# A change to a kernel

A Trainium2 kernel in Tile. Each change is traced through the code before it is run; then its result is given, and at the end why.

## The inputs

From the reference program:

~~~python
D_MODEL = 2048
BATCH = 1
SEQ = 512
DEPTH = 2
D_FOURIER = D_MODEL // 2
FOURIER_GROUPS = 8
FOURIER_GROUP_DIM = D_FOURIER // FOURIER_GROUPS
V_HEAD_DIM = 128
D_ATTN = D_MODEL // 2
N_HEADS = D_ATTN // V_HEAD_DIM
QK_NOPE_DIM = 128
QK_ROPE_DIM = 64
QK_HEAD_DIM = QK_NOPE_DIM + QK_ROPE_DIM
Q_LORA_RANK = D_MODEL // 4
KV_LORA_RANK = D_MODEL // 8
D_MIX = D_FOURIER + D_ATTN
IN_SPLITS = (D_FOURIER, D_FOURIER, Q_LORA_RANK, KV_LORA_RANK, QK_ROPE_DIM, D_ATTN)
D_IN = sum(IN_SPLITS)
ROPE_THETA = 10000.0
Q_BLOCK = 128
NORM_EPS = 1e-6
DEEPNORM_ALPHA = (2 * DEPTH) ** 0.25
DEEPNORM_BETA = (8 * DEPTH) ** -0.25
kernel_name = "hybrid_fnet_mla_deepnorm_adaln"
_drawn_inputs = setup_inputs
def setup_inputs(seed: int = 0) -> dict:
    key = jax.random.key(seed)
    ks = jax.random.split(key, 16)
    f32 = jnp.float32
    x = jax.random.normal(ks[0], (BATCH, SEQ, D_MODEL), f32)
    c = jax.random.normal(ks[1], (BATCH, D_MODEL), f32)
    offs = jax.random.randint(ks[2], (BATCH, 1), 0, SEQ, dtype=jnp.int32)
    positions = (jnp.arange(SEQ, dtype=jnp.int32)[None, :] + offs).astype(jnp.int32)
    w_ada = jax.random.normal(ks[3], (DEPTH, D_MODEL, 3 * D_MODEL), f32) * D_MODEL ** -0.5
    b_ada = 0.02 * jax.random.normal(ks[4], (DEPTH, 3 * D_MODEL), f32)
    w_in = jax.random.normal(ks[5], (DEPTH, D_MODEL, D_IN), f32) * D_MODEL ** -0.5
    q_norm = 1.0 + 0.02 * jax.random.normal(ks[6], (DEPTH, Q_LORA_RANK), f32)
    w_q_b = jax.random.normal(ks[7], (DEPTH, Q_LORA_RANK, N_HEADS * QK_HEAD_DIM), f32) * Q_LORA_RANK ** -0.5
    kv_norm = 1.0 + 0.02 * jax.random.normal(ks[8], (DEPTH, KV_LORA_RANK), f32)
    w_kv_b = jax.random.normal(ks[9], (DEPTH, KV_LORA_RANK, N_HEADS * (QK_NOPE_DIM + V_HEAD_DIM)), f32) * KV_LORA_RANK ** -0.5
    w_fmix = jax.random.normal(ks[10], (DEPTH, FOURIER_GROUPS, FOURIER_GROUP_DIM, FOURIER_GROUP_DIM), f32) * FOURIER_GROUP_DIM ** -0.5
    w_out = jax.random.normal(ks[11], (DEPTH, D_MIX, D_MODEL), f32) * (D_MIX ** -0.5 * DEEPNORM_BETA)
    ln_g = 1.0 + 0.02 * jax.random.normal(ks[12], (DEPTH, D_MODEL), f32)
    ln_b = 0.02 * jax.random.normal(ks[13], (DEPTH, D_MODEL), f32)
    return {"x": x, "c": c, "positions": positions, "w_ada": w_ada, "b_ada": b_ada,
            "w_in": w_in, "q_norm": q_norm, "w_q_b": w_q_b, "kv_norm": kv_norm,
            "w_kv_b": w_kv_b, "w_fmix": w_fmix, "w_out": w_out, "ln_g": ln_g, "ln_b": ln_b}
def setup_inputs(seed=0):
    import zlib
    import numpy as np
    out = dict(_drawn_inputs(seed))
    spreads = {}
    factors = {'b_ada': 7.037, 'q_norm': 8.0, 'w_q_b': 4.681, 'kv_norm': 8.0}
    for name, (base, spread) in spreads.items():
        noise = np.random.default_rng([zlib.crc32(name.encode()), seed]).standard_normal(out[name].shape)
        drawn = base * np.exp(spread * noise) if base else spread * noise
        out[name] = __import__('jax').numpy.asarray(drawn.astype(out[name].dtype))
    for name, factor in factors.items():
        out[name] = (out[name] * factor).astype(out[name].dtype)
    return out
~~~

## The kernel

This version passes the check below. Parts that the changes do not touch are left out, as marked.

~~~python
import math
from contextlib import ExitStack
import concourse.bass as bass
import concourse.tile as tile
from concourse import mybir
from concourse.masks import make_identity
from concourse._compat import with_exitstack
F32 = mybir.dt.float32
F32R = mybir.dt.float32r
I32 = mybir.dt.int32
AF = mybir.ActivationFunctionType
ALU = mybir.AluOpType
AX = mybir.AxisListType
PSUM = bass.MemoryType.PSUM
DRAM = bass.MemoryType.DRAM
P = 128
S = 512
D = 2048
NT = S // P
NK = D // P
H = 8
G = 8
DEPTH = 2
DIN = 3904
U0, Z0, CQ0, CKV0, ZA0 = 0, 1024, 2048, 2560, 2880
EPS = 1e-6
ALPHA = (2 * DEPTH) ** 0.25
SCALE = 1.0 / math.sqrt(192)
TWO_PI = 2.0 * math.pi
# ... lines 30 to 32 left out
MAGIC = 12582912.0
class Unit:
    def __init__(self, load, conv):
        self.load_fn, self.conv_fn = load, conv
        self.raw = self.out = None
    def load(self):
        if self.raw is None:
            self.raw = self.load_fn()
    def conv(self):
        if self.out is None:
            self.load()
            self.out = self.conv_fn(self.raw)
class Stream:
    def __init__(self, ahead_raw, ahead):
        self.units, self.ar, self.ac, self.pos = [], ahead_raw, ahead, 0
        self.limit = None
    def ahead(self, raw, conv):
        self.ar, self.ac = raw, conv
    def add(self, u):
        self.units.append(u)
    def next(self):
        self.start(1)
        self.pos += 1
        return self.units[self.pos - 1].out
    def start(self, extra=0):
        i, n = self.pos, len(self.units) if self.limit is None else self.limit
        for j in range(i, min(n, i + extra + self.ac)):
            self.units[j].conv()
        for j in range(i, min(n, i + extra + self.ar)):
            self.units[j].load()
@with_exitstack
def trunk_kernel(ctx: ExitStack, tc: tile.TileContext, x, c, positions, w_ada, b_ada, w_in, q_norm,
                 w_q_b, kv_norm, w_kv_b, w_fmix, w_out, ln_g, ln_b, dft, chan, invf, odds, out):
    nc = tc.nc
    SZ = [1, 2, 3, 4, 6]
    LEADS = [0.5, 0.6, 0.7, 0.5, 0.5]
    ZP, ZL, AP, CP, G0, G1 = 0.3, 0.5, 1.2, 2.3, 0.8, 1.6
    DL0, DLY = 2, 3
    KO = 2
    NE, HA = 5, 2
    ROWS, LR = [0, 2, 1, 3], 600
    FW, UAH, UA0, YS = 2, 6, 4, 4
    XE, RN0, PL, WL = 8, 2, 1, 2
    V, A, GP, PE, SP = nc.vector, nc.scalar, nc.gpsimd, nc.tensor, nc.sync
    const = ctx.enter_context(tc.tile_pool(name="const", bufs=1))
    wrp = ctx.enter_context(tc.tile_pool(name="wrp", bufs=3))
    acp = ctx.enter_context(tc.tile_pool(name="acp", bufs=2))
    bp = ctx.enter_context(tc.tile_pool(name="bp", bufs=35))
    adp = ctx.enter_context(tc.tile_pool(name="adp", bufs=6))
    t2p = ctx.enter_context(tc.tile_pool(name="t2p", bufs=9))
    smp = ctx.enter_context(tc.tile_pool(name="smp", bufs=4))
    psa = ctx.enter_context(tc.tile_pool(name="psa", bufs=4, space=PSUM))
    psm = ctx.enter_context(tc.tile_pool(name="psm", bufs=4, space=PSUM))
    drp = ctx.enter_context(tc.tile_pool(name="drp", bufs=1, space=DRAM))
    uid = [0]
    def nm(s):
        uid[0] += 1
        return f"{s}{uid[0]}"
    def big(shape, dt=F32R):
        return bp.tile(shape, dt, tag="b", name=nm("b"))
    def wraw(shape):
        return wrp.tile(shape, F32, tag="wr", name=nm("wr"))
    def t2(shape, dt=F32):
        return t2p.tile(shape, dt, tag="t2", name=nm("t2"))
    def sm(n, tag):
        return smp.tile([P, n], F32, tag=tag, name=nm(tag), bufs=4 if tag in ('mx', 'ssum') else 2)
    def pa():
        return psa.tile([P, 512], F32, tag="pa", name=nm("pa"))
    def pm():
        return psm.tile([P, 512], F32, tag="pm", name=nm("pm"))
    def f(ap):
        return ap.bitcast(F32)
    def split(hi, lo, src):
        A.copy(hi, src)
        V.tensor_tensor(lo, src, f(hi), op=ALU.subtract)
    def mm3(o, lh, ll, rh, rl, first, last):
        PE.matmul(o, lh, rh, start=first, stop=False)
        PE.matmul(o, lh, rl, start=False, stop=False)
        PE.matmul(o, ll, rh, start=False, stop=last)
    ct = const.tile([P, NK], F32, name="ct")
    vec = t2([108, P])
    posi = const.tile([P, NT], I32, name="posi")
    invt = const.tile([P, 32], F32, name="invt")
# ... lines 116 to 122 left out
    for tb in range(NT):
        t = [big([P, 1024], F32) for _ in range(2)]
        for j in range(2):
            SP.dma_start(t[j], x[0, tb * P:(tb + 1) * P, j * 1024:(j + 1) * 1024])
            if small:
                SP.dma_start(*small.pop(0))
        xt.append(t)
    ident = const.tile([P, P], F32, name="ident")
    make_identity(nc, ident)
    odd = const.tile([1, 258], F32R, name="odd")
    GP.dma_start(odd, odds)
    identr = const.tile([P, P], F32R, name="identr")
    V.tensor_copy(identr, ident)
    mhalf = const.tile([P, 4], F32, name="mhalf")
    V.memset(mhalf, -0.5)
    cact = const.tile([P, NK], F32, name="cact")
    A.activation(cact, ct, AF.Silu)
    def rsqrt_eps(dst, src, n, tag, mul=1.0):
        t = sm(n, tag + "_v")
        V.tensor_scalar(t, src, mul, EPS, op0=ALU.mult, op1=ALU.add)
        GP.tensor_tensor(dst, t, mhalf[:, :n], op=ALU.pow)
    pv = pm()
    PE.transpose(out=pv[:, :108], in_=vec, identity=ident[:108, :108])
    vecT = const.tile([P, 108], F32, name="vecT")
    V.tensor_copy(vecT, pv[:, :108])
    for l in range(DEPTH):
        V.tensor_scalar(vecT[:, 48 * l + 16:48 * l + 32], vecT[:, 48 * l + 16:48 * l + 32], 1.0, None, op0=ALU.add)
    xs = drp.tile([S, D], F32, name="xs")
    szd = drp.tile([2 * H, P, S], F32, name="szd")
    gated = drp.tile([DEPTH, D], F32, name="gated")
    modT = [const.tile([P, 48], F32, name=f"modT{l}") for l in range(DEPTH)]
    def ada_load(l, r, nr, pieces):
        w, o = sum(n for _, n in pieces), 0
        if l == 0 and pieces[0][0] < SZ[0] * P:
            t = big([P, nr, w], F32)
        else:
            t = adp.tile([P, nr, w], F32, tag="ada", name=nm("ada"))
        for c0, n in pieces:
            (GP if l == 1 and c0 >= 32 * P else SP).dma_start(t[:, :, o:o + n],
                         w_ada[l].rearrange("(p r) c -> p r c", p=P)[:, r:r + nr, c0:c0 + n])
            o += n
        return t
    def ada_finish(l, red, c0, n, parts):
        m, b = (t.rearrange("p (a k) -> p a k", k=16)[:, c0 // 16:c0 // 16 + parts, c0 % 16:c0 % 16 + n]
                for t in (modT[l], vecT[:, 48 * l:48 * l + 48]))
        V.tensor_tensor(m, red.rearrange("p (a k) -> p a k", a=parts), b, op=ALU.add)
    def ada_tiles(l, pieces):
        nr = 1024 // sum(n for _, n in pieces)
        t = []
        for r0 in range(0, NK, nr):
            if r0 == 12:
                st.units[0].load()
            t.append(ada_load(l, r0, nr, pieces))
        return t
    late, gates_done = [], []
    def ada(l, pieces, cols, tiles=None):
# ... lines 179 to 181 left out
        acc = acp.tile([P, 1024], F32, tag="acc", name=nm("acc"))[:, :two * w].rearrange("p (a n) -> p a n", a=two)
        for r0 in range(0, NK, nr):
            t = tiles[r0 // nr] if tiles else ada_load(l, r0, nr, pieces)
            for r in range(r0, r0 + nr):
# ... lines 186 to 213 left out
        yield
    def finish_late(steps=None):
        for e in list(late):
            if steps is not None:
                e[0] -= steps
            if steps is None or e[0] <= 0:
                late.remove(e)
                e[1]()
    def pairs(k0, nk):
        return [(k, min(2, k0 + nk - k)) for k in range(k0, k0 + nk, 2)]
    STEPS = [(sum(SZ[:i]), n) for i, n in enumerate(SZ)]
    def first_blocks(k, nk):
        return ([(k * P, nk * P), (D + k * P, nk * P)],
                (k, nk, 2))
    def chunks(nk):
        return [min(4, nk - i) for i in range(0, nk, 4)]
    def background():
        for k0, nk in STEPS[1:]:
            for n in chunks(nk):
                yield from ada(0, *first_blocks(k0, n))
                k0 += n
        for l, lo, hi in ((0, 32, 48), (1, 0, 32), (1, 32, 48)):
            for c0 in range(lo, hi, 8):
                if (l, c0) == (1, 32):
                    yield True
                yield from ada(l, [(c0 * P, 1024)], (c0, 8, 1))
    bg = background()
    stop = [False]
    credit = [0.0]
    def bg_step(n):
        finish_late(1)
        credit[0] += n
        while credit[0] >= 0.999:
            credit[0] -= 1.0
            if not stop[0]:
                stop[0] = next(bg, False)
    def ln_stats(stats, tag):
        mv = sm(2, tag + "_mv")
        V.bn_aggr(mv, stats)
        rstd = sm(1, tag + "_rstd")
        rsqrt_eps(rstd, mv[:, 1:2], 1, tag)
        return mv, rstd
    def bns():
        return smp.tile([P, 4, 6], F32, tag="bns", name=nm("bns"))
    def normalise(t, sums=None):
        nmr, nmean = sm(1, 'nmr'), sm(1, 'nmean')
        if sums is not None:
            acc, rstd = sm(2, 'lnacc'), sm(1, 'ln_rstd')
            def junk():
                return adp.tile([P, 1024], F32, tag="ada", name=nm("junk"))
# ... lines 264 to 275 left out
        V.tensor_tensor(nmr, nmean, rstd, op=ALU.mult)
        for j in range(2):
            A.activation(t[j], t[j], AF.Identity, scale=rstd, bias=nmr)
    def transposed(xh, k):
        ps = pm()
        for tb in range(NT):
            PE.transpose(out=ps[:, tb * P:(tb + 1) * P],
                         in_=xh[tb][k // 8][:, (k % 8) * P:(k % 8) * P + P], identity=ident)
        return ps
    def make_h(l, src, k):
        t = t2([P, S])
        A.activation(t, src, AF.Identity, scale=modT[l][:, 16 + k:17 + k], bias=modT[l][:, k:k + 1])
        hk = big([P, 2, S])
        split(hk[:, 0], hk[:, 1], t)
        return hk
    for tb in range(NT):
        normalise(xt[tb])
    def dense(src, row0, col0, n, nr=2):
        def load():
            t = wraw([P, nr, n])
            SP.dma_start(t, src[row0:row0 + nr * P, col0:col0 + n].rearrange("(r p) c -> p r c", p=P))
            return t
        def conv(t):
            h, l = big([P, nr, n]), big([P, nr, n])
            split(h, l, t)
            return h, l
        return Unit(load, conv)
    orow = const.tile([P, NK], F32, name="orow")
    xacc = [None]
    def fold_unit(src, k, act=None):
        def load():
            t = wraw([P, 1024])
            SP.dma_start(t, src[k * P:(k + 1) * P, U0:U0 + 1024])
            return t
        def conv(t):
            if act is not None:
                h[k] = act(k)
            w, hi, lo = big([P, 1024], F32), big([P, 1024]), big([P, 1024])
            c = t.rearrange("p (g c) -> p g c", c=P)
            e = w[:, 0:512].rearrange("p (g c) -> p g c", c=64)
            V.tensor_tensor(e[:, :, 1:64], c[:, :, 1:64], c[:, :, 127:64:-1], op=ALU.add)
            V.tensor_tensor(w[:, 520:1024].rearrange("p (g c) -> p g c", c=63), c[:, :, 1:64], c[:, :, 127:64:-1],
                            op=ALU.subtract)
            A.copy(e[:, :, 0], c[:, :, 0])
            A.copy(w[:, 512:520], c[:, :, 64])
            split(hi, lo, w)
            r = orow[:, k:k + 1]
            if k == 0:
                xacc[0] = acp.tile([P, 1024], F32, tag="acc", name=nm("xacc"))
                V.tensor_scalar(xacc[0][:, :520], w[:, :520], r, None, op0=ALU.mult)
            else:
                V.scalar_tensor_tensor(out=xacc[0][:, :520], in0=w[:, :520], scalar=r, in1=xacc[0][:, :520],
                                       op0=ALU.mult, op1=ALU.add)
            return hi, lo
        return Unit(load, conv)
    def gcol(l, i):
        return vecT[:, 96 + 4 * l + i:97 + 4 * l + i]
    def kcol(l, i):
        return vecT[:, 104 + 2 * l + i:105 + 2 * l + i]
    def scaled(hi, lo, src, g):
        A.activation(hi, src, AF.Copy, scale=g)
        V.scalar_tensor_tensor(out=lo, in0=src, scalar=g, in1=f(hi), op0=ALU.mult, op1=ALU.subtract)
    def wq_unit(l, h0, nh, off, n):
        def load():
            t = wraw([P, 4, nh, n])
            for k in range(4):
                SP.dma_start(t[:, k], w_q_b[l, k * P:(k + 1) * P, :].rearrange(
                    "p (h c) -> p h c", c=192)[:, h0:h0 + nh, off:off + n])
            return t.rearrange("p k h c -> p k (h c)")
        def conv(t):
            s = [big([P, 2, 2, nh * n]) for _ in range(2)]
            for k in range(4):
                scaled(s[k // 2][:, 0, k % 2], s[k // 2][:, 1, k % 2], t[:, k], gcol(l, k))
            return lambda a, k: s[k // 2][:, a, k % 2]
        return Unit(load, conv)
    def wkv_unit(l, h0):
        def load():
            t = wraw([P, 2, 512])
            SP.dma_start(t, w_kv_b[l, :, h0 * 256:h0 * 256 + 512].rearrange("(k p) c -> p k c", p=P))
            return t
        def conv(t):
            s = [big([P, 2, 512]) for _ in range(2)]
            for k in range(2):
                scaled(s[k][:, 0], s[k][:, 1], t[:, k], kcol(l, k))
            return lambda a, k: s[k][:, a].rearrange("p (h s c) -> p h s c", h=2, s=2)
        return Unit(load, conv)
    st = Stream(4, 2)
    ends = []
    CQ, CKV = (CQ0, 512), (CKV0, 320)
    ZF = [(Z0, 512), (Z0 + 512, 512)]
    ZA = [(ZA0, 512), (ZA0 + 512, 512)]
    FIRST = [CQ, CKV] + ZF + ZA
    LAST = [CQ, CKV] + ZA + ZF
    def add_groups(src, groups):
        for c0, n in groups:
            for k2 in range(8):
                st.add(dense(src, k2 * 256, c0, n))
    for l in range(DEPTH):
        if l == 0:
            for k0, nk in STEPS:
                for g in FIRST if k0 + nk < NK else LAST:
                    for k, n in pairs(k0, nk):
                        st.add(dense(w_in[l], k * P, *g, n))
            for k in range(NK):
                st.add(fold_unit(w_in[l], k, lambda k: first_eo(k)))
            for k in range(2):
                st.add(wq_unit(l, 4 * k, 4, 128, 64))
        else:
            add_groups(w_in[l], [ZA[0], ZF[0]])
            for k in range(NK):
                st.add(fold_unit(w_in[l], k))
            add_groups(w_in[l], [ZF[1], CQ, CKV])
            for k2 in range(8):
                if k2 in (0, 4):
                    st.add(wq_unit(l, k2, 4, 128, 64))
                st.add(dense(w_in[l], k2 * 256, *ZA[1]))
        for h0 in range(0, H, 2):
            st.add(wkv_unit(l, h0))
            st.add(wq_unit(l, h0, 2, 0, 128))
        add_groups(w_out[l], [(c0, 512) for c0 in range(0, D, 512)])
        ends.append(len(st.units))
    def tm_half(banks, w, act, k0, n, first, last, tbs=range(NT)):
        wh, wl = w
        nr = wh.shape[1]
        for tb in tbs:
            ts = slice(tb * P, (tb + 1) * P)
            for i in range(nr):
                a = act[k0 + i]
                mm3(banks[tb][:, :n], a[:, 0, ts], a[:, 1, ts], wh[:, i], wl[:, i],
                    first and i == 0, last and i == nr - 1)
    def fm_half(banks, w, act, k0, first, last):
        wh, wl = w
        nr = wh.shape[1]
        for j in range(4):
            js = slice(j * P, (j + 1) * P)
            for i in range(nr):
                a = act[k0 + i]
                mm3(banks[j], wh[:, i, js], wl[:, i, js], a[:, 0], a[:, 1],
                    first and i == 0, last and i == nr - 1)
    def folded_constants(l):
        def keep(shape, dt=F32R):
            n[0] += 1
            if n[0] <= (6 if l else 4):
                return adp.tile(shape, dt, tag="ada", name=nm("fc"))
            return big(shape, dt)
        n = [0]
        cw, nq, dt = [[None, None], [None, None]], [], []
        cc = big([P, 2, P], F32)
        GP.dma_start(cc, chan.rearrange("a p c -> p a c"))
        wf = big([P, G, P], F32)
        SP.dma_start(wf, w_fmix[l].rearrange("g m d -> m g d"))
        for hf in range(2):
            for a in range(3):
                lhs = big([P, P], F32)
                if a < 2:
                    for d in range(2):
                        V.tensor_copy(lhs[:, d * 64:d * 64 + 64], cc[:, a, 0:64])
                else:
                    V.tensor_copy(lhs, cc[:, 0, 64:65].broadcast_to([P, P]))
                ps = pm()
                PE.matmul(ps, lhs, wf[:, hf * 4:hf * 4 + 4].rearrange("p g d -> p (g d)"), start=True, stop=True)
                t = keep([P, 2, 512])
                if a < 2:
                    GP.memset(f(t), 0.0)
                    for d in range(2):
                        rs = slice(d * 64, d * 64 + 64)
                        o, i = (x.rearrange("p (g e c) -> p g e c", e=2, c=P)[:, :, d] for x in (t[rs, 0], ps[rs]))
                        A.copy(o, i)
                        V.tensor_tensor(t[rs, 1].rearrange("p (g e c) -> p g e c", e=2, c=P)[:, :, d], i, f(o),
                                        op=ALU.subtract)
                    cw[a][hf] = t
                else:
                    for g in range(4):
                        cs, m = slice(g * P, g * P + P), ident[:, 120 + hf * 4 + g:121 + hf * 4 + g]
                        scaled(t[:, 0, cs], t[:, 1, cs], ps[:, cs], m)
                    nq.append(t)
        for k in range(2):
            t = keep([P, 2, S])
            for a in range(2):
                GP.dma_start(t[:, a], dft[a, k * P:(k + 1) * P, :])
            dt.append(t)
        return cw, nq, dt
    def rotary_tables():
        posf = const.tile([P, NT], F32, name="posf")
        V.tensor_copy(posf, posi)
        sin_t = const.tile([P, NT, 32], F32, name="sin_t")
        cos_t = const.tile([P, NT, 32], F32, name="cos_t")
# ... lines 463 to 467 left out
        V.tensor_scalar(turns, turns, MAGIC, None, op0=ALU.subtract)
# ... lines 469 to 473 left out
        V.tensor_tensor(cos_t, cos_t, cos_t, op=ALU.mult)
# ... lines 475 to 477 left out
    def make_xT(k0, k1):
        for k in range(k0, k1, 2):
            if k0 == 0:
                t = adp.tile([P, 2, S], F32, tag="ada", name=nm("xT"))
            else:
                t = big([P, 2, S], F32)
            for i in range(2):
                A.copy(t[:, i], transposed(xt, k + i))
            xT.append(t)
    pieces0, cols0 = first_blocks(0, SZ[0])
    make_xT(0, 2)
    tiles0 = ada_tiles(0, pieces0)
    st.units[0].conv()
    st.units[1].load()
    make_xT(2, XE)
    for _ in ada(0, pieces0, cols0, tiles0):
        pass
    st.units[1].conv()
    finish_late()
    h = [None] * NK
    for k in range(SZ[0]):
        h[k] = make_h(0, xT[k // 2][:, k % 2], k)
    st.start()
    make_xT(XE, NK)
    def first_eo(k):
        t, v = t2([P, S]), t2([P, S])
        A.activation(t, xT[k // 2][:, k % 2], AF.Identity, scale=modT[0][:, 16 + k:17 + k], bias=modT[0][:, k:k + 1])
        V.tensor_tensor(v[:, 0:256], t[:, 0:256], t[:, 256:512], op=ALU.add)
        V.tensor_tensor(v[:, 256:512], t[:, 0:256], t[:, 256:512], op=ALU.subtract)
        A.copy(orow[:, k:k + 1], v[:, 256:257])
        hk = big([P, 2, S])
        split(hk[:, 0], hk[:, 1], v)
        return hk
    def pair_h(p, k):
        ps = pm()
        t, v = t2([P, 2, 2, P]), t2([P, 2, 2, P])
        for i in range(2):
# ... lines 515 to 533 left out
    cw = dt = xh = None
    hold = [None]
    early = []
    for l in range(DEPTH):
        sums = {}
        def tm_group(g, work=lambda: None, ada=0):
            banks = [pa() for _ in range(NT)]
            for k2 in range(8):
                tm_half(banks, st.next(), h, k2 * 2, g[1], k2 == 0, k2 == 7)
                bg_step(ada)
                if k2 < 7:
                    work()
            return banks
        def first_group():
            banks = [pa() for _ in range(4)]
            def part(w, k0, p, last):
                wh, wl = w
                for j in range(4):
                    js = slice(j * P, (j + 1) * P)
                    o = banks[j].rearrange("p (x b t) -> p x b t", x=2, b=2)[:, :, p]
                    for i in range(2):
                        ah, al = (h[k0 + i][:, a].rearrange("p (x b t) -> p x b t", x=2, b=2)[:, :, p]
                                  for a in range(2))
                        mm3(o, wh[:, i, js], wl[:, i, js], ah, al, p == 0 and k0 + i == 0, last and i == 1)
            for k2 in range(NE):
                part(early[k2], k2 * 2, 0, False)
# ... lines 560 to 565 left out
            for k2 in range(NE, 8):
                fm_half(banks, st.next(), h, k2 * 2, False, k2 == 7)
            return banks
        def fm_group(work=lambda: None, ada=0):
            banks = [pa() for _ in range(4)]
            for k2 in range(8):
                fm_half(banks, st.next(), h, k2 * 2, k2 == 0, k2 == 7)
                bg_step(ada)
                if k2 < 7:
                    work()
            return banks
        yf = []
        def u_pass():
            e, o, b = [pa(), pa()], [pa(), pa()], [pm(), pm()]
            for k in range(NK):
                wh, wl = st.next()
                for p in range(2):
                    es, os_ = slice(p * P, p * P + P), slice(256 + p * P, 256 + p * P + P)
                    for bank, ts, cs in ((e[p], es, slice(256, 520)), (b[p], es, slice(0, 256)),
                                         (o[p], os_, slice(520, 1024))):
                        mm3(bank[:, :cs.stop - cs.start], h[k][:, 0, ts], h[k][:, 1, ts], wh[:, cs], wl[:, cs],
                            k == 0, k == NK - 1)
            un = big([P, 2, 2, 2, P])
            GP.memset(f(un), 0.0)
            ue, uo = [], []
            for p in range(2):
                t = big([P, 2, 512])
                split(t[:, 0, 256:512], t[:, 1, 256:512], e[p][:, 0:256])
                split(un[:, 0, p, 0, 120:128], un[:, 0, p, 1, 120:128], e[p][:, 256:264])
                ue.append(t)
            for p in range(2):
                t = big([P, 2, 8, 64])
                split(t[:, 0, :, 1:64], t[:, 1, :, 1:64], o[p][:, :504].rearrange("p (g c) -> p g c", c=63))
                for a in range(2):
                    V.memset(f(t[:, a, :, 0]), 0.0)
                uo.append(t.rearrange("p a g c -> p a (g c)"))
            for p in range(2):
                split(ue[p][:, 0, 0:256], ue[p][:, 1, 0:256], b[p][:, 0:256])
            onesr = t2([P, P], F32R)
            V.memset(f(onesr), 1.0)
            xa = big([P, 1024])
            xl = big([P, 1024])
            split(xa[:, :520], xl[:, :520], xacc[0][:, :520])
            xr = big([1, 2, 512])
            for c0, c1 in ((0, 256), (256, 520)):
                ps = pm()
                PE.matmul(ps[:, :c1 - c0], onesr, xa[:, c0:c1], start=True, stop=False)
                PE.matmul(ps[:, :c1 - c0], onesr, xl[:, c0:c1], start=False, stop=True)
                split(xr[0:1, 0, c0:c0 + 256], xr[0:1, 1, c0:c0 + 256], ps[0:1, 0:256])
                if c1 == 520:
                    split(un[0:1, 1, 0, 0, 120:128], un[0:1, 1, 0, 1, 120:128], ps[0:1, 256:264])
            return ue, uo, un, xr
        def fourier_folded(u):
            ue, uo, un, xr = u
            def cosines(dst, kk, rr, n):
                ps = pm()
                for k in range(2):
                    mm3(ps[:, 0:258], kk[k][0], kk[k][1], dt[k][:, 0, 0:258], dt[k][:, 1, 0:258], k == 0, False)
                for a in range(2):
                    PE.matmul(ps[:, 0:258], rr[a], odd, start=False, stop=a == 1)
                split(dst[:, 0, 0:n], dst[:, 1, 0:n], ps[:, 0:n])
            an = big([P, 2, S])
            cosines(an, [(un[:, 0, k, 0], un[:, 0, k, 1]) for k in range(2)], [un[0:1, 1, 0, a] for a in range(2)], 258)
            yield
            for b in range(4):
                bs = slice(b * P, b * P + P)
                at = big([P, 2, S])
                cosines(at, [(ue[k][:, 0, bs], ue[k][:, 1, bs]) for k in range(2)], [xr[0:1, a, bs] for a in range(2)], 257)
                ps = pm()
                for k in range(2):
                    mm3(ps[:, 0:256], uo[k][:, 0, bs], uo[k][:, 1, bs], dt[k][:, 0, 256:512], dt[k][:, 1, 256:512],
                        k == 0, k == 1)
                split(at[:, 0, 257:512], at[:, 1, 257:512], ps[:, 1:256])
                yield
                yf.append(big([P, 2, S], F32))
                for i in range(2):
                    g = 2 * b + i
                    y = yf[-1][:, i]
                    gs = slice((g % 4) * P, (g % 4) * P + P)
                    c, s_, n = cw[0][g // 4], cw[1][g // 4], nq[g // 4]
                    pp, pq = pm(), pm()
                    mm3(pp[:, 0:258], c[:, 0, gs], c[:, 1, gs], at[:, 0, 0:258], at[:, 1, 0:258], True, False)
                    mm3(pp[:, 0:258], n[:, 0, gs], n[:, 1, gs], an[:, 0, 0:258], an[:, 1, 0:258], False, True)
                    mm3(pq[:, 0:256], s_[:, 0, gs], s_[:, 1, gs], at[:, 0, 256:512], at[:, 1, 256:512], True, True)
                    ev = t2([P, 258])
                    A.copy(ev, pp[:, 0:258])
                    V.tensor_tensor(y[:, 1:256], ev[:, 1:256], pq[:, 1:256], op=ALU.subtract)
                    V.tensor_tensor(y[:, 257:512], ev[:, 1:256], pq[:, 1:256], op=ALU.add)
                    V.tensor_copy(y[:, 0:257:256], ev[:, 0:257:256])
                    yield
        def gates():
            for j in range(8):
                sz = t2([P, S])
                SP.dma_start(sz, szd[H + j])
                yj = yf[j // 2][:, j % 2]
                V.tensor_tensor(yj, yj, sz, op=ALU.mult)
                yield
        def unfolded(banks, dst):
            for j in range(4):
                t, z = t2([P, S]), t2([P, S])
                A.copy(t, banks[j])
                V.tensor_tensor(z[:, 0:256], t[:, 0:256], t[:, 256:512], op=ALU.add)
                V.tensor_tensor(z[:, 256:512], t[:, 0:256], t[:, 256:512], op=ALU.subtract)
                A.activation(z, z, AF.Silu, scale=0.5)
                SP.dma_start(szd[dst + j], z)
        def runner(gen, n=1):
            def run():
                for _ in range(n):
                    next(gen, None)
            return run
        def drain(gen):
            for _ in gen:
                pass
        def latent(src, n, nt):
            if l == 0 and nt == 320:
                p = src
            elif l == 0:
                t = [big([P, 2, nt], F32) for _ in range(2)]
                p = [t[tb // 2][:, tb % 2] for tb in range(NT)]
                for tb in range(NT):
                    A.copy(p[tb], src[tb])
            else:
                t = [big([P, 2, nt], F32) for _ in range(2)]
                p = [t[tb % 2][:, tb // 2] for tb in range(NT)]
                for tb in range(2):
                    b = t2([P, S])
                    A.copy(b[:, :nt], src[tb + 2][:, :nt])
                    V.tensor_tensor(p[tb], src[tb][:, :nt], b[:, :nt], op=ALU.add)
                    V.tensor_tensor(p[tb + 2], src[tb][:, :nt], b[:, :nt], op=ALU.subtract)
            half = 0.5 if l else 1.0
            ssq = sm(4, 'ssq')
            for tb in range(NT):
                junk = t2([P, 512])
                A.activation(junk[:, :n], p[tb][:, :n], AF.Square, accum_out=ssq[:, tb:tb + 1])
            rstd = sm(4, 'rrstd')
            rsqrt_eps(rstd, ssq, 4, 'rms', half * half / n)
            for tb in range(NT):
                V.tensor_scalar(p[tb][:, :n], p[tb][:, :n], rstd[:, tb:tb + 1], half, op0=ALU.mult, op1=ALU.mult)
            return p
        def to_feat(p, k):
            ps = pm()
            for tb in range(NT):
                PE.transpose(out=ps[:, tb * P:(tb + 1) * P], in_=p[tb][:, k * P:(k + 1) * P], identity=ident)
            t = big([P, 2, S])
            split(t[:, 0], t[:, 1], ps)
            return t
        def rotary_key(p):
            kr = t2([P, NT, 64])
            krt = t2([P, NT, 32])
            for tb in range(NT):
                x1, x2 = p[tb][:, 256:288], p[tb][:, 288:320]
                V.tensor_tensor(kr[:, tb, 0:32], x1, cos_t[:, tb], op=ALU.mult)
                V.tensor_tensor(krt[:, tb], x2, sin_t[:, tb], op=ALU.mult)
                V.tensor_tensor(kr[:, tb, 0:32], kr[:, tb, 0:32], krt[:, tb], op=ALU.subtract)
                V.tensor_tensor(kr[:, tb, 32:64], x2, cos_t[:, tb], op=ALU.mult)
                V.tensor_tensor(krt[:, tb], x1, sin_t[:, tb], op=ALU.mult)
                V.tensor_tensor(kr[:, tb, 32:64], kr[:, tb, 32:64], krt[:, tb], op=ALU.add)
            kb = big([P, 2, NT, 2, 64])
            if l == 0:
                split(kb[:, 0, :, 0], kb[:, 1, :, 0], kr)
            else:
                scaled(kb[:, 0, :, 0], kb[:, 1, :, 0], kr, 0.5)
            for a in range(2):
                V.tensor_copy(kb[:, a, :, 1], f(kb[:, a, :, 0]))
            return kb
        def transposed_key(kb):
            t = big([P, 2, S])
            for a in range(2):
                ps = pm()
                for tb in range(NT):
                    PE.transpose(out=ps[:, tb * P:(tb + 1) * P].bitcast(F32R),
                                 in_=kb[:, a, tb].rearrange("p d c -> p (d c)"), identity=identr)
                A.copy(t[:, a], ps)
            return t
        cq, ckv, krs = [], [], []
        def latent_q(src):
            p = latent(src, 512, 512)
            yield
            cq.extend(to_feat(p, k) for k in range(4))
        def latent_kv(src):
            p = latent(src, 256, 320)
            kb = rotary_key(p)
            yield
            ckv.extend(to_feat(p, k) for k in range(2))
            yield
            krs.append(transposed_key(kb))
        y = []
        qrs, vs, qs, ks = {}, {}, {}, {}
        def rotary_queries(n):
            pending = []
            for i, (hh, tb) in enumerate((hh, tb) for hh in range(0, H, 4) for tb in range(NT)):
                if i > 0 and i % n == 0:
                    yield
                    while pending:
                        pending.pop(0)()
                if tb == 0:
                    wr = st.next()
                    qr = [big([P, 2, S]) for _ in range(2)]
                    for j in range(4):
                        qrs[hh + j] = qr[j // 2][:, j % 2]
                ts = slice(tb * P, (tb + 1) * P)
                ps = pm()
                for k in range(4):
                    mm3(ps[:, 0:256], cq[k][:, 0, ts], cq[k][:, 1, ts], wr(0, k), wr(1, k), k == 0, k == 3)
                pr = ps[:, 0:256].rearrange("p (h c) -> p h c", c=64)
                cb = cos_t[:, tb:tb + 1].broadcast_to([P, 4, 32])
                sb = sin_t[:, tb:tb + 1].broadcast_to([P, 4, 32])
                qs_ = t2([P, 4, 64])
                qt = t2([P, 4, 32])
                V.tensor_tensor(qs_[:, :, 0:32], pr[:, :, 0:32], cb, op=ALU.mult)
                V.tensor_tensor(qt, pr[:, :, 32:64], sb, op=ALU.mult)
                V.tensor_tensor(qs_[:, :, 0:32], qs_[:, :, 0:32], qt, op=ALU.subtract)
                V.tensor_tensor(qs_[:, :, 32:64], pr[:, :, 32:64], cb, op=ALU.mult)
                V.tensor_tensor(qt, pr[:, :, 0:32], sb, op=ALU.mult)
                V.tensor_tensor(qs_[:, :, 32:64], qs_[:, :, 32:64], qt, op=ALU.add)
                qb = t2([P, 4, 2, 64], F32R)
                scaled(qb[:, :, 0], qb[:, :, 1], qs_, SCALE)
                def transposes(qb=qb, qr=qr, ts=ts):
                    pt = pm()
                    for j in range(4):
                        PE.transpose(out=pt[:, j * P:(j + 1) * P].bitcast(F32R),
                                     in_=qb[:, j].rearrange("p a c -> p (a c)"), identity=identr)
                    for j in range(2):
                        A.copy(qr[j][:, :, ts], pt[:, j * 256:j * 256 + 256].rearrange("p (h t) -> p h t", h=2))
                pending.append(transposes)
            yield
            while pending:
                pending.pop(0)()
# ... lines 794 to 824 left out
        def scores(hd, qh):
# ... lines 826 to 841 left out
            return es
        def probs_T(es):
            pts = []
            for kp in range(2):
# ... lines 846 to 856 left out
        def weighted(hd, qh, pts):
            if qh == 0:
                sz = t2([P, S])
                SP.dma_start(sz, szd[hd])
                pys[hd] = (pm(), sz)
            py, sz = pys[hd]
            for kb in range(NT):
                v, t = vs[hd, kb], pts[kb // 2]
                mm3(py[:, qh * 256:qh * 256 + 256], v[:, 0], v[:, 1], t[:, 0, kb % 2], t[:, 1, kb % 2],
                    kb == 0, kb == 3)
            if qh == 1:
                yg = t2([P, S])
                V.tensor_tensor(yg, py, sz, op=ALU.mult)
                t = big([P, 2, S])
                split(t[:, 0], t[:, 1], yg)
                y.append(t)
        def spill(zg, zs):
            for j in range(4):
                SP.dma_start(szd[zg * 4 + j], zs[j])
        if l == 0:
            for step, (k0, nk) in enumerate(STEPS):
                final = k0 + nk == NK
                if step > 0:
                    finish_late()
                for k in range(k0, k0 + nk) if step else ():
                    h[k] = make_h(0, xT[k // 2][:, k % 2], k)
                left = [0 if final else float(sum(NK // (1024 // (256 * n)) for n in chunks(STEPS[step + 1][1])))]
                pace = left[0] / (6.0 * len(pairs(k0, nk)) * LEADS[step])
                def k_group(g, banks, work=lambda: None):
                    n = g[1]
                    k00, k01 = (0, NK) if g == CQ else (k0, k0 + nk)
                    for k, nr in pairs(k0, nk):
                        w = st.next()
                        p_ = min(pace, left[0])
                        left[0] -= p_
                        bg_step(p_ if p_ > 0 else 0 if g == LAST[-1] and final else ZL if final else ZP)
                        if g in ZF or g in ZA:
                            fm_half(banks, w, h, k, k == k00, k + nr == k01)
                        else:
                            tm_half(banks, w, h, k, n, k == k00, k + nr == k01)
                        work()
                    if g == CQ:
                        return banks
                    if k0 == 0:
                        sums[g] = [big([P, 2, n], F32) for _ in range(2)]
                    s_ = [sums[g][tb // 2][:, tb % 2] for tb in range(NT)]
                    for tb in range(NT):
                        if k0 == 0:
                            A.copy(s_[tb], banks[tb][:, :n])
                        else:
                            V.tensor_tensor(s_[tb], s_[tb], banks[tb][:, :n], op=ALU.add)
                    return s_
                if step == 0:
                    keep = [pa() for _ in range(NT)]
                if not final:
                    for i, g in enumerate(FIRST):
                        k_group(g, keep if g == CQ else [pm() for _ in range(NT)])
                        if step == 0 and i == 3:
                            cos_t, sin_t = rotary_tables()
                    continue
                def pas():
                    return [pa() for _ in range(NT)]
                lq = latent_q(k_group(CQ, keep))
                next(lq)
                lkv = latent_kv(k_group(CKV, pas(), runner(lq)))
                next(lkv)
                for i, (g, dst) in enumerate(zip(LAST[2:], (0, 1, 2, 3))):
                    if i == 3:
                        finish_late()
                        st.ahead(4, UA0)
                    zs = k_group(g, pas(), runner(lkv) if i == 0 else lambda: None)
                    for j in range(4):
                        A.activation(zs[j], zs[j], AF.Silu)
                    spill(dst, zs)
                drain(lkv)
                cw, nq, dt = folded_constants(0)
                u = u_pass()
                st.ahead(4, 2)
                fb, rq = fourier_folded(u), rotary_queries(1)
                for i in range(8):
                    next(fb, None)
                    next(rq, None)
                    next(fb, None)
                drain(fb)
                gt = gates()
        else:
            unfolded(first_group(), 0)
            st.ahead(4, UAH)
            with tc.issue_after(hold[0]):
                banks = fm_group(ada=G0)
            unfolded(banks, H)
            cw, nq, dt = folded_constants(1)
            st.ahead(4, 2)
            fb = fourier_folded(u_pass())
            unfolded(fm_group(runner(fb, FW)), H + 4)
            drain(fb)
            gt = gates()
            lq = latent_q(tm_group(CQ, runner(gt)))
            drain(gt)
            next(lq)
            lkv = latent_kv(tm_group(CKV, runner(lq), G1))
            next(lkv)
            rq = rotary_queries(1)
            def last():
                next(lkv, None)
                next(rq, None)
            next(rq)
            unfolded(fm_group(last, G1), 4)
            drain(lkv)
        project(0)
        drain(rq)
        todo = [(hd, qh) for hd in range(H) for qh in range(2)]
        es, pts = {}, {}
        for i in range(len(todo) + WL):
            if i < len(todo):
                hd, qh = todo[i]
                if l == 0:
                    bg_step(AP)
                es[i] = scores(hd, qh)
                if qh == 1 and hd % 2 == 0 and hd + 2 < H:
                    project(hd + 2)
            if 0 <= i - PL < len(todo):
                pts[i - PL] = probs_T(es.pop(i - PL))
            next(gt, None)
            next(gt, None)
            if YS <= i < YS + 4:
# ... lines 983 to 988 left out
        st.limit = ends[l]
        rt = [[None, None] for _ in range(NT)]
        stats = [bns() for _ in range(NT)]
        lgb = {}
        def residual(g, tb, bank, gb):
            r = rt[tb][g // 2][:, (g % 2) * 512:(g % 2) * 512 + 512]
            V.tensor_tensor(bank, bank, gb, op=ALU.mult)
            V.scalar_tensor_tensor(out=r, in0=r, scalar=ALPHA, in1=bank, op0=ALU.mult, op1=ALU.add)
            V.bn_stats(stats[tb][:, g], r)
# ... lines 998 to 1015 left out
        for g in range(4):
# ... lines 1017 to 1040 left out
            else:
# ... lines 1042 to 1049 left out
                for i, src in enumerate((ln_g, ln_b)):
                    lgb[i] = [adp.tile([P, 1024], F32, tag='ada', name=nm('lgb')) for _ in range(2)]
# ... lines 1052 to 1070 left out
_INS = ['x', 'c', 'positions', 'w_ada', 'b_ada', 'w_in', 'q_norm', 'w_q_b', 'kv_norm', 'w_kv_b',
        'w_fmix', 'w_out', 'ln_g', 'ln_b']
_OUTS = [((1, 512, 2048), 'float32')]
# ... lines 1074 to 1084 left out
    chan = (np.stack([np.cos(b), np.sin(b)]) / 256.0).astype(np.float32)
# ... lines 1086 to 1088 left out
def kernel(**inputs):
# ... lines 1090 to 1102 left out
    for name, a in given.items():
        arrays[f"in_{name}_dram"] = a
        args.append(nc.dram_tensor(f"in_{name}_dram", a.shape, _mybir.dt.from_np(a.dtype), kind="ExternalInput").ap())
    for i, (shape, dtype) in enumerate(_OUTS):
        dt = _mybir.dt.from_np(_np.dtype(dtype))
        args.append(nc.dram_tensor(f"out_{i}_dram", shape, dt, kind="ExternalOutput").ap())
# ... lines 1109 to 1116 left out
~~~

## The check

Each version is built for the chip and then run in the instruction-level simulator with its race detector on. The run must end, and the outputs must be finite and agree with the reference within bounds. A version can fail by a data race, a semaphore race, a deadlock, NaN or inf, wrong values, a read of memory that it has not written, or a refusal by the build. The simulator fills memory that was never written with NaN and refuses most reads of bytes that still belong to an earlier tile. Tile gives a tile its slot at its first write; tiles of one tag take their slots in the order in which the code first writes them, while other ready work may be reordered; a deadlock over slots is found when the kernel is built. The race detector takes semaphore waits and drains, with what follows from them, as order. Queue order serves between TensorE's matmuls and transposes, except in the row-tile case below; on another engine it does not order a compute instruction's write after an earlier compute instruction's read, whatever the distance. It also counts as data races, when nothing orders them, two engines on one PSUM bank and 32-partition quadrant, reads included; two matmuls from different row tiles of one tiling mode into one bank and quadrant; and two Pool instructions in which different Q7 cores both read or both write the same 16 partitions, the cores being counted from each operand's start partition. A wait on an engine's compute instruction covers its earlier compute instructions. Most reads of SBUF or PSUM bytes last written under another tensor's name are refused, padding included.

## Change 1, to the kernel above

~~~diff
--- before.py
+++ after.py
@@ -66,12 +66,13 @@
     nc = tc.nc
     SZ = [1, 2, 3, 4, 6]
     LEADS = [0.5, 0.6, 0.7, 0.5, 0.5]
-    ZP, ZL, AP, CP, G0, G1 = 0.3, 0.5, 1.2, 2.3, 0.8, 1.6
+    ZP, ZL, AP, CP, G0, G1 = 0.0, 1.6, 1.4, 2.4, 0.8, 1.6
     DL0, DLY = 2, 3
     KO = 2
     NE, HA = 5, 2
     ROWS, LR = [0, 2, 1, 3], 600
-    FW, UAH, UA0, YS = 2, 6, 4, 4
+    FW, UAH, UA0, YS = 2, 6, 3, 4
+    UPAT = [0, 1, 1, 2, 1, 1, 2, 2, 1, 2, 1, 2]
     XE, RN0, PL, WL = 8, 2, 1, 2
     V, A, GP, PE, SP = nc.vector, nc.scalar, nc.gpsimd, nc.tensor, nc.sync
     const = ctx.enter_context(tc.tile_pool(name="const", bufs=1))
@@ -149,6 +150,7 @@
         V.tensor_scalar(vecT[:, 48 * l + 16:48 * l + 32], vecT[:, 48 * l + 16:48 * l + 32], 1.0, None, op0=ALU.add)
     xs = drp.tile([S, D], F32, name="xs")
     szd = drp.tile([2 * H, P, S], F32, name="szd")
+    lat = drp.tile([2 * NT, P, 512], F32, name="lat")
     gated = drp.tile([DEPTH, D], F32, name="gated")
     modT = [const.tile([P, 48], F32, name=f"modT{l}") for l in range(DEPTH)]
     def ada_load(l, r, nr, pieces):
@@ -373,11 +375,15 @@
     for l in range(DEPTH):
         if l == 0:
             for k0, nk in STEPS:
-                for g in FIRST if k0 + nk < NK else LAST:
+                last, m, ku = k0 + nk == NK, 0, 0
+                for g in LAST if last else FIRST:
                     for k, n in pairs(k0, nk):
                         st.add(dense(w_in[l], k * P, *g, n))
-            for k in range(NK):
-                st.add(fold_unit(w_in[l], k, lambda k: first_eo(k)))
+                        if last and g in ZA + ZF:
+                            for _ in range(UPAT[m]):
+                                st.add(fold_unit(w_in[l], ku, lambda k: first_eo(k)))
+                                ku += 1
+                            m += 1
             for k in range(2):
                 st.add(wq_unit(l, 4 * k, 4, 128, 64))
         else:
@@ -575,32 +581,36 @@
                     work()
             return banks
         yf = []
-        def u_pass():
-            e, o, b = [pa(), pa()], [pa(), pa()], [pm(), pm()]
-            for k in range(NK):
-                wh, wl = st.next()
-                for p in range(2):
-                    es, os_ = slice(p * P, p * P + P), slice(256 + p * P, 256 + p * P + P)
-                    for bank, ts, cs in ((e[p], es, slice(256, 520)), (b[p], es, slice(0, 256)),
-                                         (o[p], os_, slice(520, 1024))):
-                        mm3(bank[:, :cs.stop - cs.start], h[k][:, 0, ts], h[k][:, 1, ts], wh[:, cs], wl[:, cs],
-                            k == 0, k == NK - 1)
+        def u_start():
+            return [[pm(), pm()] for _ in range(2)]
+        def u_step(banks, k):
+            wh, wl = st.next()
+            for p in range(2):
+                for x in range(2):
+                    ts = slice(256 * x + p * P, 256 * x + p * P + P)
+                    n = 252 if x else 260
+                    for b in range(2):
+                        cs = slice(520 * x + b * n, 520 * x + b * n + n)
+                        mm3(banks[p][b][:, 260 * x:260 * x + n], h[k][:, 0, ts], h[k][:, 1, ts], wh[:, cs], wl[:, cs],
+                            k == 0 and x == 0, k == NK - 1)
+        def u_finish(banks):
             un = big([P, 2, 2, 2, P])
             GP.memset(f(un), 0.0)
             ue, uo = [], []
             for p in range(2):
+                a, b = banks[p]
                 t = big([P, 2, 512])
-                split(t[:, 0, 256:512], t[:, 1, 256:512], e[p][:, 0:256])
-                split(un[:, 0, p, 0, 120:128], un[:, 0, p, 1, 120:128], e[p][:, 256:264])
+                split(t[:, 0, 0:260], t[:, 1, 0:260], a[:, 0:260])
+                split(t[:, 0, 260:512], t[:, 1, 260:512], b[:, 0:252])
+                split(un[:, 0, p, 0, 120:128], un[:, 0, p, 1, 120:128], b[:, 252:260])
                 ue.append(t)
-            for p in range(2):
                 t = big([P, 2, 8, 64])
-                split(t[:, 0, :, 1:64], t[:, 1, :, 1:64], o[p][:, :504].rearrange("p (g c) -> p g c", c=63))
-                for a in range(2):
-                    V.memset(f(t[:, a, :, 0]), 0.0)
+                for i, ps in enumerate((a, b)):
+                    gs = slice(4 * i, 4 * i + 4)
+                    split(t[:, 0, gs, 1:64], t[:, 1, gs, 1:64], ps[:, 260:512].rearrange("p (g c) -> p g c", c=63))
+                for x in range(2):
+                    GP.memset(f(t[:, x, :, 0]), 0.0)
                 uo.append(t.rearrange("p a g c -> p a (g c)"))
-            for p in range(2):
-                split(ue[p][:, 0, 0:256], ue[p][:, 1, 0:256], b[p][:, 0:256])
             onesr = t2([P, P], F32R)
             V.memset(f(onesr), 1.0)
             xa = big([P, 1024])
@@ -738,12 +748,29 @@
                 A.copy(t[:, a], ps)
             return t
         cq, ckv, krs = [], [], []
+        def stash(p, i, n):
+            for tb in range(NT):
+                SP.dma_start(lat[i * NT + tb, :, :n], p[tb][:, :n])
+        def unstash(i, n):
+            t = [big([P, 2, n], F32) for _ in range(2)]
+            p = [t[tb // 2][:, tb % 2] for tb in range(NT)]
+            for tb in range(NT):
+                SP.dma_start(p[tb], lat[i * NT + tb, :, :n])
+            return p
         def latent_q(src):
             p = latent(src, 512, 512)
+            if l == 0:
+                stash(p, 0, 512)
+                yield
+                p = unstash(0, 512)
             yield
             cq.extend(to_feat(p, k) for k in range(4))
         def latent_kv(src):
             p = latent(src, 256, 320)
+            if l == 0:
+                stash(p, 1, 320)
+                yield
+                p = unstash(1, 320)
             kb = rotary_key(p)
             yield
             ckv.extend(to_feat(p, k) for k in range(2))
@@ -889,7 +916,7 @@
                         w = st.next()
                         p_ = min(pace, left[0])
                         left[0] -= p_
-                        bg_step(p_ if p_ > 0 else 0 if g == LAST[-1] and final else ZL if final else ZP)
+                        bg_step(p_ if p_ > 0 else ZP if not final else ZL if g in (CQ, CKV) else 0)
                         if g in ZF or g in ZA:
                             fm_half(banks, w, h, k, k == k00, k + nr == k01)
                         else:
@@ -918,20 +945,31 @@
                     return [pa() for _ in range(NT)]
                 lq = latent_q(k_group(CQ, keep))
                 next(lq)
-                lkv = latent_kv(k_group(CKV, pas(), runner(lq)))
+                lkv = latent_kv(k_group(CKV, pas()))
                 next(lkv)
+                finish_late()
+                st.ahead(4, UA0)
+                ub, ku, todo_u = None, 0, iter(UPAT)
+                def u_steps():
+                    nonlocal ub, ku
+                    for _ in range(next(todo_u)):
+                        if ub is None:
+                            ub = u_start()
+                        u_step(ub, ku)
+                        ku += 1
                 for i, (g, dst) in enumerate(zip(LAST[2:], (0, 1, 2, 3))):
                     if i == 3:
-                        finish_late()
-                        st.ahead(4, UA0)
-                    zs = k_group(g, pas(), runner(lkv) if i == 0 else lambda: None)
+                        next(lq)
+                        next(lkv)
+                        cw, nq, dt = folded_constants(0)
+                    zs = k_group(g, pas(), u_steps)
                     for j in range(4):
                         A.activation(zs[j], zs[j], AF.Silu)
                     spill(dst, zs)
+                st.ahead(4, 2)
+                u = u_finish(ub)
+                drain(lq)
                 drain(lkv)
-                cw, nq, dt = folded_constants(0)
-                u = u_pass()
-                st.ahead(4, 2)
                 fb, rq = fourier_folded(u), rotary_queries(1)
                 for i in range(8):
                     next(fb, None)
@@ -947,7 +985,10 @@
             unfolded(banks, H)
             cw, nq, dt = folded_constants(1)
             st.ahead(4, 2)
-            fb = fourier_folded(u_pass())
+            ub = u_start()
+            for k in range(NK):
+                u_step(ub, k)
+            fb = fourier_folded(u_finish(ub))
             unfolded(fm_group(runner(fb, FW)), H + 4)
             drain(fb)
             gt = gates()
~~~

### Trace

1. The diff, hunk by hunk.
 - Constants: ZP, ZL, AP and CP (pacing only), UA0 4 to 3, and a new `UPAT` of 12 entries.
 - `lat`: a DRAM tile [8, 128, 512].
 - Stream: the layer 0 fold units are interleaved into the ZA and ZF units of the final step.
 - `u_pass` becomes `u_start` (four `pm` banks), `u_step` and `u_finish`. The odd-column memset moves from V to GP.
 - `stash`/`unstash`: layer 0 latents go through `lat`, with one more yield in each generator.
 - `bg_step` pacing in `k_group`.
 - Layer 0 final step: `u_steps` runs as `work`, and `folded_constants(0)` moves to `i == 3`, before the last group and before `u_finish`.
 - Layer 1: start, sixteen steps and finish, called in a row.

2. Stream order. Does consumption match? The final step has k0=10, nk=6, so `pairs` gives 3 units a group. ZA+ZF has 4 groups, so m runs 0..11. UPAT sums to 0+1+1+2+1+1+2+2+1+2+1+2 = 16, so ku runs 0..15. In `k_group`, `st.next()` takes the dense unit and `work()` then takes UPAT[m] fold units, which is the order of adding. The entries per group are 2, 4, 5 and 5. It closes on `for _ in range(next(todo_u))`.

3. Column split in `u_step`. For x=0, n=260: columns 0:260 go to bank b=0 and 260:520 to b=1, both at bank columns 0:260. For x=1, n=252: columns 520:772 and 772:1024 go at bank columns 260:512. `u_finish` takes a[0:260], b[0:252] (columns 260:512) and b[252:260] (columns 512:520). Then it takes 252 = 4·63 odd columns from each bank. Together they rebuild the earlier layout. Token slices are 0, 128 for x=0 and 256, 384 for x=1, as before. Values agree.

4. Two groups in one bank: does one clear the other? `k == 0 and x == 0` sets start only on the x=0 matmul at k=0. That clears the whole bank's bits. The x=1 matmul at k=0 then finds clear bits on columns 260:512 and overwrites, and its next two terms add. At k=1 there is no start, so all add. The Trainium skill's PSUM page gives this as one of two sound idioms: first_mm only on the first matmul in the bank, disjoint columns later.

5. `stash`/`unstash`. `lat[i*NT+tb, :, :n]` is written for i=0 with n=512 and for i=1 with n=320, and read with the same n; Tile orders the two by its tracking of `lat`. In layer 0 `lq` has yields after stash, after unstash, then `to_feat`. The `next(lq)` at `i == 3` stops after unstash, and `next(lkv)` stops after `rotary_key`. Neither calls `pm()`. The remaining `drain` calls run `to_feat` after `u_finish`.

6. Who holds `pm` in the final step? `psm` has bufs=4. `u_start` returns `[[pm(), pm()] for _ in range(2)]`, which is four tiles. UPAT[0]=0, so at m=1 of group i=0 `u_step(ub, 0)` writes all four: p=0 with b=0,1, then p=1 with b=0,1. All four slots are therefore owned from k=0. They are released only after their last accessors, the `split` reads in `u_finish`, which need the matmuls of k=15.

7. Does anything between k=0 and `u_finish` ask for a fifth `pm` tile? `fold_unit`'s `first_eo` uses t2 and big only. The k groups use `pas()`, which is the `pa` tag. At `i == 3`, `folded_constants(0)` runs `ps = pm()` and `PE.matmul(ps, lhs, wf[...])` six times. At that point u steps 0..10 are written and 11..15 are not. So the first such matmul needs a slot that waits for `u_finish`.

8. That alone might only delay it: the u matmuls of k=11..15 target banks already held, and ready work may pass. The question is whether k=11..15 can become ready while `ps` waits. They need the fold units' `hi, lo` and `h[k]`, which are `big` tiles of tag "b".

9. Which conversions come after `folded_constants` in code? With `st.ahead(4, 3)`, `next` calls `start(1)`, converting four units from pos. The last `next` of group i=2 is for fold 10, converting f10, d9, f11, f12. The rest, d10, f13, d11, f14, f15, are converted in group i=3, after `folded_constants`. Their `big` tiles are first written after all of its `big` tiles in code order.

10. Which `big` tile of `folded_constants` depends on `ps`? `keep` gives `adp` for n≤4 in layer 0: hf=0 a=0,1,2 and hf=1 a=0. The fifth (hf=1, a=1) is big, but `GP.memset(f(t), 0.0)` writes it first without `ps`. The sixth (hf=1, a=2, the second `nq`) is `big([P, 2, 512])`, and its first write is `scaled(t[:, 0, cs], ..., ps[:, cs], m)`, which reads `ps`.

11. The chain, then. The first write of that `nq` waits for `ps`. `ps` waits for a `pm` slot, the slot for the `u_finish` splits, and those for u step 15. Step 15 needs fold unit 15's `hi, lo`, whose tag "b" tiles may be first written only after that `nq`. Each link is forced by tag order or data. The loop is closed, whatever the count of free `big` slots, since the order within the tag binds even with slots free. d10 of the last group is blocked in the same way.

12. Could an escape exist? No `pm` tile is freed earlier: the u banks are read nowhere before `u_finish`. The four `pa` banks are a separate pool. In the code before the change, `folded_constants` preceded `u_pass`, with no u banks open, so no such loop arose.

13. Remaining places. The layer 1 call has `folded_constants(1)` before `u_start`, and no `pm` user lies between `u_start` and `u_finish`. The GP memset writes column 0 of each group, disjoint from the 1:64 written by `split`. The `finish` lines inside `ada` are left out and not relied on; `finish_late()` runs before the loop.

14. Weighing. Numerics, accumulation flags and stream order hold. The slot cycle at `i == 3` through `pm` and "b" is certain on every schedule and is met when the slots are assigned, before any simulation. The forecast is a deadlock found at build.

Verdict before the run: it deadlocks (chance of passing: 4 in 100).

### Result

The version deadlocked.

~~~text
DeadlockException: Deadlock detected!
Tile wr618_3235 (needed by I-3236, InstDMACopy from kernel.py::310) is waiting for a slot of tag 'wr' of pool 'wrp' (bufs=3); all of that tag's slots are held by wr572_2991, wr608_3160, wr615_3205.
Tile pm583_3079 (needed by I-3080, InstMatmult from kernel.py::442) is waiting for a slot of tag 'pm' of pool 'psm' (bufs=4); all of that tag's slots are held by pm463_2276, pm464_2277, pm465_2278, pm466_2279.
If the tiles on a line above must be live at the same time, raise bufs= for their tag or give some of them another tag.
  line 1150, in kernel: with _tile.TileContext(nc) as tc:
~~~

## Why change 1 failed

Another version passed the same check. Against the failing version (the hunks that bear on the fault; 3 others are left out):

~~~diff
--- before.py
+++ after.py
@@ -418,7 +418,13 @@
                 a = act[k0 + i]
                 mm3(banks[j], wh[:, i, js], wl[:, i, js], a[:, 0], a[:, 1],
                     first and i == 0, last and i == nr - 1)
-    def folded_constants(l):
+    def constants_raw(l):
+        cc = big([P, 2, P], F32)
+        GP.dma_start(cc, chan.rearrange("a p c -> p a c"))
+        wf = big([P, G, P], F32)
+        SP.dma_start(wf, w_fmix[l].rearrange("g m d -> m g d"))
+        return cc, wf
+    def folded_constants(l, raw=None):
         def keep(shape, dt=F32R):
             n[0] += 1
             if n[0] <= (6 if l else 4):
@@ -426,10 +432,7 @@
             return big(shape, dt)
         n = [0]
         cw, nq, dt = [[None, None], [None, None]], [], []
-        cc = big([P, 2, P], F32)
-        GP.dma_start(cc, chan.rearrange("a p c -> p a c"))
-        wf = big([P, G, P], F32)
-        SP.dma_start(wf, w_fmix[l].rearrange("g m d -> m g d"))
+        cc, wf = raw or constants_raw(l)
         for hf in range(2):
             for a in range(3):
                 lhs = big([P, P], F32)
@@ -961,13 +965,14 @@
                     if i == 3:
                         next(lq)
                         next(lkv)
-                        cw, nq, dt = folded_constants(0)
+                        raw = constants_raw(0)
                     zs = k_group(g, pas(), u_steps)
                     for j in range(4):
                         A.activation(zs[j], zs[j], AF.Silu)
                     spill(dst, zs)
                 st.ahead(4, 2)
                 u = u_finish(ub)
+                cw, nq, dt = folded_constants(0, raw)
                 drain(lq)
                 drain(lkv)
                 fb, rq = fourier_folded(u), rotary_queries(1)
~~~

The first matmul of `folded_constants(0)`, `PE.matmul(ps, lhs, wf[...])`, needs pm583. All four `pm` slots are held by pm463 to pm466, the banks that `u_start` returns. They are read only in `u_finish`, after u step 15.

At `i == 3` only u steps 0 to 10 are written. Of the later ones, steps 13 to 15 need conversions coded after `folded_constants(0)`; folds 11 and 12 are converted before it. Counting names, the `wr` holders are the raw loads of the second-last dense unit (wr572), fold 13 (wr608) and the last dense unit (wr615); wr618 is fold 14. Their conversions write `big` tiles, whose tag order places them behind the second `nq`, first written by `scaled(..., ps[:, cs], m)`, which needs `ps`. Tag "b" is not in the message, so that link is likely. The deciding rule, slots taken at first write in code order within a tag, is the check's; the message supplies the holders.

The repair places `folded_constants(0, raw)` after `u_finish(ub)` and leaves only the DMA loads, `constants_raw(0)`, at `i == 3`. That cures the cycle. In the passing kernel `folded_constants(0)` preceded `u_pass`, with no u bank open.

The three hunks left out are not printed, so what they cure cannot be read here.

On a chip. The build stops while the instructions are being ordered, so no program exists and nothing reaches a chip.

The trace in hindsight. The forecast reached the real cause. Steps 6 to 11 decided it, and their counts recompute: four banks, steps 0 to 10 written, sixth `keep` tile dependent on `ps`. The message confirms the `pm` holders; it does not name tag "b", though the stuck `wr` tiles fit.

Step 14 is false: "Numerics, accumulation flags and stream order hold". `h[k] = act(k)` replaces h[10] to h[15] by folded sums before the last group's `fm_half` reads them: folds 10 to 12 are converted by the last `next` of `i == 2`, and 13 to 15 each before the dense unit that uses them. That group would get wrong values (not run); the printed hunks of the passing version do not touch this write. The trace never tested this write.

To carry over. When a call is moved between the opening of accumulation banks and their evacuation, count that tag's slots and follow each later conversion through its tag's first-write order. When units are interleaved, check also which shared list entries their conversions overwrite before later readers.
